# Adaptive-norm stack of feed-forward, Hyena and mLSTM blocks over latent tokens

A Trainium2 kernel in raw Bass, and a series of changes to it. Each change is traced through the code, then its result is given.

The kernel runs feed-forward, Hyena and mLSTM blocks over 256 context and 256 latent tokens. Weights arrive in 172 blocks: SP loads `w_raw`, the scalar engine copies it to `w_hi`, the vector engine subtracts into `w_lo`, and PE multiplies with both, ordered by `w_loaded`, `w_hi_done`, `w_lo_done` and `w_used`. The mLSTM tail handles eight tiles, four heads by two latent halves. PE spreads each head's two gate rows once. For each tile the scalar engine takes exponentials into `pd`, the pool engine masks `score`, and the vector engine builds `pc` in nine steps counted by `a_dve`. PE then transposes `pc`, the scalar engine copies it to `pt`, PE multiplies by `v_tok`, and the result lands in `ht` for its statistics, with semaphores ordering each handover.

## The inputs

The reference program's inputs, by name, type and shape:

~~~text
x: float32 [1, 256, 1024]
c: float32 [1, 1024]
ctx: float32 [1, 256, 1024]
c_ctx: float32 [1024]
ada_w: float32 [2, 1024, 9216]
ada_b: float32 [2, 9216]
norm_g: float32 [2, 3, 1024]
final_g: float32 [1024]
ffn_w_in: float32 [2, 2, 1024, 5632]
ffn_w_out: float32 [2, 2, 2816, 1024]
hy_w_in: float32 [1, 1024, 3072]
hy_b_in: float32 [1, 3072]
hy_conv_w: float32 [1, 3, 3072]
hy_conv_b: float32 [1, 3072]
hy_f_w1: float32 [1, 33, 64]
hy_f_b1: float32 [1, 64]
hy_f_w2: float32 [1, 64, 64]
hy_f_b2: float32 [1, 64]
hy_f_w3: float32 [1, 64, 4096]
hy_f_b3: float32 [1, 4096]
hy_f_freq: float32 [1, 2, 64]
hy_log_decay: float32 [1, 2, 2, 1024]
hy_skip: float32 [1, 2, 1024]
hy_w_out: float32 [1, 1024, 1024]
hy_b_out: float32 [1, 1024]
ml_w_up: float32 [1, 1024, 4096]
ml_conv_w: float32 [1, 3, 2048]
ml_conv_b: float32 [1, 2048]
ml_w_q: float32 [1, 512, 4, 4]
ml_w_k: float32 [1, 512, 4, 4]
ml_w_v: float32 [1, 512, 4, 4]
ml_w_gate: float32 [1, 6144, 16]
ml_b_gate: float32 [1, 16]
ml_norm_g: float32 [1, 2048]
ml_skip: float32 [1, 2048]
ml_w_down: float32 [1, 2048, 1024]
~~~

## The kernel

This version passes the check below. Parts that the changes do not touch are left out, as marked.

~~~python
import math
from contextlib import ExitStack
import numpy as np
import concourse.bass as bass
from concourse import mybir
F32 = mybir.dt.float32
F32R = mybir.dt.float32r
ALU = mybir.AluOpType
ACT = mybir.ActivationFunctionType
P = 128
D = 1024
KT = D // P
CTX = 256
LAT = 256
TOK = CTX + LAT
FF = 2816
FT = FF // P
NFI = FF // 256
NFO = FT // 2
NORM_EPS = 1e-6
BLK = 2048
INNER = 2 * D
HEADS = 4
DH = INNER // HEADS
HT = DH // P
IT = INNER // P
FILT = 64
EMB = 33
BANDS = (EMB - 1) // 2
NSUB = 6
ADA_PAIRS = 6
ALLC, LATC = slice(0, TOK), slice(CTX, TOK)
SEQS = ((slice(0, CTX), 0), (slice(CTX, TOK), 1))
G_FFN = [0, 49, 82, 139]
G_HYIN, G_HYOUT, G_MLUP, G_MLDN = 33, 45, 115, 131
N_BLOCKS = 172
def column_places():
    at, n = {}, 0
    for name, k in (("norm_g", 48), ("final_g", 8), ("hy_b_in", 24), ("hy_conv_w", 72), ("hy_conv_b", 24),
                    ("hy_skip", 16), ("hy_b_out", 8), ("ml_conv_w", 48), ("ml_conv_b", 16), ("ml_norm_g", 16),
                    ("ml_skip", 16), ("ada_b", 144), ("cond", 16), ("f_freq", 2), ("f_b1", 1), ("f_b2", 1),
                    ("b_gate", 4), ("mean_w", 1), ("eps_norm", 1), ("eps_ml", 1), ("eps_filt", 1),
                    ("neg_t", 2), ("tap_mask", 2), ("one", 1), ("cond_sel", 2), ("warm", 1)):
        at[name] = n
        n += k
    return at, n
def build(nc, dram):
    at, n_vec = column_places()
    with ExitStack() as ctx:
        place = [-(-nc.sbuf_base // 64) * 64]
        def fixed(name, shape, dt=F32):
            n = int(np.prod(shape[1:])) * 4
            t = nc.alloc_sbuf_tensor_at(name, shape, dt, offset=place[0])
            place[0] += -(-n // 32) * 32
            return t
        def over(name, shape, offset, dt=F32):
            return nc.alloc_sbuf_tensor_at(name, shape, dt, offset=offset)
        def sem(name):
            return ctx.enter_context(nc.semaphore(name))
# ... lines 60 to 85 left out
        def col(name, i=0, n=1):
            return vec[:, at[name] + i:at[name] + i + n]
# ... lines 88 to 117 left out
        w4 = over("w4", [P, 3, IT, 4], kst_at + 24576)
        v_tok = over("v_tok", [P, 4, INNER], kst_at)
        score = over("score", [P, HEADS, 2, TOK], scr_at)
        xs = over("xs", [P, IT, LAT], scr_at + 16384)
        k_head = over("k_head", [P, HT, TOK], scr_at + 32768)
# ... lines 123 to 130 left out
        row_e = over("row_e", [P, 2, TOK], ada_at + 8192)
        row_g = over("row_g", [P, 2, TOK], ada_at + 12288)
        gsum = over("gsum", [P, TOK], ada_at + 12288)
        mask = over("mask", [P, 2, 2, LAT], act_at)
        pd = [over("pd0", [P, 2, TOK], act_at + 4096), over("pd1", [P, 2, TOK], ada_at + 4096)]
        score_b = over("score_b", [P, HEADS, 2, LAT], tmp_at)
        ht = [over(f"ht{j}", [P, INNER], act_at + 8192 + 16384 * j) for j in range(2)]
        pt = over("pt", [P, 2, 4, P], act_at + 16384)
        pc = over("pc", [P, TOK], act_at + 20480)
        acols = over("acols", [P, 256], act_at + 22528)
        ym = over("ym", [P, IT, LAT], scr_at)
        out_sb = over("out_sb", [P, KT, LAT], scr_at)
        ps = ctx.enter_context(nc.psum_tensor("ps", [P, 8, 512], F32))
        s_const, s_tok, s_pos = sem("const_loaded"), sem("tokens_loaded"), sem("pos_loaded")
        s_mlp, s_w3, s_decay, s_fdft = sem("mlp_loaded"), sem("w3_loaded"), sem("decay_loaded"), sem("filter_dft_loaded")
        s_dft, s_bdt, s_mask, s_out = sem("dft_loaded"), sem("gate_w_loaded"), sem("mask_loaded"), sem("out_stored")
        w_loaded = [sem("w_loaded0"), sem("w_loaded1")]
        w_hi_done, w_lo_done, w_used = sem("w_hi_done"), sem("w_lo_done"), sem("w_used")
# ... lines 149 to 165 left out
        kq_done, kq_evac, v_done, v_evac, qkv_done = (
            sem("kq_done"), sem("kq_evac"), sem("v_done"), sem("v_evac"), sem("qkv_done"))
        sc_done, sc_evac, z_evac = sem("sc_done"), sem("sc_evac"), sem("z_evac")
        sel_done, row_act, row_dve = sem("sel_done"), sem("row_act"), sem("row_dve")
        rcol_done, rcol_ready, bc_done, a_dve, a_exp = (
            sem("rcol_done"), sem("rcol_ready"), sem("bc_done"), sem("a_dve"), sem("a_exp"))
        pt_done, pt_evac, pv_done, pv_evac, stat_done = (
            sem("pt_done"), sem("pt_evac"), sem("pv_done"), sem("pv_evac"), sem("stat_done"))
        hn_std, hn_ready, hnt_done, ym_step = sem("hn_std"), sem("hn_ready"), sem("hnt_done"), sem("ym_step")
        out_ready = sem("out_ready")
        IN_BEFORE = [0, 11, 15, 26, 37, 45]
        OUT_BLOCKS = [G_FFN[0] + 22, G_HYOUT, G_FFN[1] + 22, G_FFN[2] + 22, G_MLDN, G_FFN[3] + 22]
        OUT_N = [NFO, 4, NFO, NFO, 8, NFO]
        NORM_BLOCKS = [0] + [g + n for g, n in zip(OUT_BLOCKS, OUT_N)]
        ROW = {s: i + 1 for i, s in enumerate(
            ("zero", "gsum0", "gsum1", "i0", "f0", "i1", "f1", "lf", "cum0", "cum1", "cum2", "cum3", "g",
             "max0", "max1", "max2", "max3", "m"))}
        PE_F = {s: i + 1 for i, s in enumerate(
            ["mlp0", "mlp1"] + [f"{s}{u}" for u in range(4) for s in ("taps", "re", "im", "sums")])}
        ACT_F = {s: i + 1 for i, s in enumerate(
            ["sin0", "sin1", "decay0", "window0"]
            + [f"{s}{u + (s in ('decay', 'window'))}" for u in range(4)
               for s in ("squares", "decay", "window", "re", "im", "sums") if u < 3 or s not in ("decay", "window")]
            + ["std"])}
        DVE_F = {s: i + 1 for i, s in enumerate(
            ["ones_row"] + [f"arg{g}_{k}" for g in range(2) for k in range(7)]
            + [f"{s}{u}" for u in range(4) for s in ("taps", "sum", "diff", "half", "all")] + ["rstd"])}
        A_STEPS = 9
        R = slice(0, HEADS)
        block = ctx.enter_context(nc.Block())
        @block.sync
        def _(sp):
            def load_w(g, i=0):
                if g >= 2:
                    sp.wait_ge(w_lo_done, g - 1 + 2 * i)
                src = dram["w_stream"][g] if isinstance(i, int) else \
                    dram["w_stream"][bass.ds(g + 2 * i, 1)].rearrange("a p n -> (a p) n")
                sp.dma_start(w_raw[:, g % 2, :], src).then_inc(w_loaded[g % 2], 16)
            def load_pairs(g, n):
                with sp.Fori(0, n) as i:
                    load_w(g, i)
                    load_w(g + 1, i)
            sp.dma_start(fsmall[:], dram["fsmall"]).then_inc(s_mlp, 16)
            sp.dma_start(vec[:], dram["vec"]).then_inc(s_mlp, 16)
            sp.dma_start(w3aug[0:FILT + 1, :], dram["w3aug"]).then_inc(s_w3, 16)
            sp.dma_start(edecay[:], dram["log_decay"].to_broadcast([P, 4096])).then_inc(s_decay, 16)
            sp.dma_start(dft_f[:], dram["dft_f"]).then_inc(s_fdft, 16)
            sp.dma_start(ones[:], dram["ones"]).then_inc(s_const, 16)
            sp.dma_start(ident[:], dram["ident"]).then_inc(s_const, 16)
            sp.wait_ge(f_pe, PE_F["taps0"])
            sp.dma_start(h[:], dram["tokens"]).then_inc(s_tok, 16)
# ... lines 217 to 244 left out
            sp.wait_ge(w_used, G_MLDN)
            sp.dma_start(mask[:], dram["mask"]).then_inc(s_mask, 16)
            load_pairs(133, 19)
            load_w(171)
# ... lines 249 to 252 left out
        def _(pool):
            for s in range(2):
                pool.dma_start(ada_raw[:, s], dram["ada_stream"][s]).then_inc(ada_loaded[s], 16)
            with pool.Fori(1, ADA_PAIRS * NSUB) as q:
                for s in range(2):
                    pool.wait_ge(ada_used, 2 * q - 1 + s)
                    pool.dma_start(ada_raw[:, s],
                                   dram["ada_stream"][bass.ds(2 * q + s, 1)].rearrange("a p k n -> (a p) k n")
                                   ).then_inc(ada_loaded[s], 16)
            pool.wait_ge(s_mask, 16)
            pool.wait_ge(row_dve, ROW["g"])
            for it in range(8):
                hd, jt = it // 2, it % 2
                pool.wait_ge(sc_evac, hd + 1)
                pool.tensor_tensor(score_b[:, hd, jt], score[:, hd, jt, LATC], mask[:, 1, jt], ALU.mult).then_inc(masked, 1)
                pool.wait_ge(masked, 2 * it + 1)
                pool.tensor_tensor(score[:, hd, jt, LATC], score[:, hd, jt, LATC], mask[:, 0, jt],
                                   ALU.mult).then_inc(masked, 1)
        @block.scalar
        def _(act):
            def split_w(g, i=0):
                if g >= N_BLOCKS:
                    return
                act.wait_ge(w_loaded[g % 2], 16 * (g // 2 + 1) + 16 * i)
                if g >= 2:
                    act.wait_ge(w_used, g - 1 + 2 * i)
                act.activation(w_hi[:, g % 2, :], w_raw[:, g % 2, :], ACT.Copy).then_inc(w_hi_done, 1)
# ... lines 280 to 289 left out
            def affine(n, cols):
                act.wait_ge(ada_mods, ADA_PAIRS * n + 2)
                for k in range(KT):
                    act.wait_ge(tn_ready, 8 * n + k + 1)
                    for c, cd in SEQS:
                        if c.start >= cols.start:
                            last = act.activation(act_hi[:, k, c], tn[:, k % 4, c], ACT.Identity,
                                                  bias=mods[:, 24 * n + k, cd:cd + 1])
                    last.then_inc(uhi_ready, 1)
            def ffn_in(f, cols, first_out):
                g0 = G_FFN[f]
                def step(p, i=0):
                    if p > 0 or f > 0:
                        act.wait_ge(mul_done, NFI * f + p + i)
                    act.wait_ge(w_used, g0 + 2 * p + 1 + 2 * i)
                    act.activation(silu_g[:, :, cols], ps[:, 0:2, cols], ACT.Silu).then_inc(silu_done, 1)
                    split_w(g0 + 2 * p + 2, i)
                    if p == NFI - 1:
                        first_out()
                    split_w(g0 + 2 * p + 3, i)
# ... lines 310 to 315 left out
                def split_in(b, i=0):
                    if b < 2:
                        first_ready(act, b)
                    else:
                        act.wait_ge(w_used, g0 + b - 1 + 2 * i)
                    s = 2 * (b % 2)
                    act.activation(act_hi[:, s:s + 2, cols], src(b, i), ACT.Copy).then_inc(in_hi, 1)
                def step(b, i=0):
                    split_w(g0 + b + 2, i)
                    if b + 2 < nb:
                        split_in(b + 2, i)
                def first():
                    split_in(0)
                    split_in(1)
                def rest():
                    loops = (nb - 3) // 2
                    if loops:
                        with act.Fori(0, loops) as i:
                            step(0, i)
                            step(1, i)
                    for b in range(2 * loops, nb - 1):
                        step(b)
# ... lines 338 to 377 left out
            def hidden_tiles(cols):
                return lambda b, i: hidden[:, bass.ds(2 * b + 4 * i, 2), cols]
            def ffn(f, n, cols):
                first, rest = out_proj(n, cols, hidden_tiles(cols), lambda e, b: e.wait_ge(in_free, 2 * f + b + 1))
                ffn_in(f, cols, first)
                rest()
                squares(n + 1, cols)
# ... lines 385 to 429 left out
            for j in range(8):
# ... lines 431 to 445 left out
                for t in range(2):
# ... lines 447 to 450 left out
                    act.wait_ge(v_done, tile + 1)
                    act.activation(v_tok[:, :, tile * P:tile * P + P],
                                   ps[:, 6, :].rearrange("p (a c) -> p a c", a=4), ACT.Copy).then_inc(v_evac, 1)
                if j % 2:
                    act.wait_ge(sc_done, j // 2 + 1)
                    act.activation(score[:, j // 2], ps[:, 4:6, :], ACT.Copy, scale=DH ** -0.5).then_inc(sc_evac, 1)
            act.wait_ge(xs_done, IT)
            def z_step(j, i=0):
                act.wait_ge(w_used, G_MLUP + 9 + j + 2 * i)
                act.activation(zs[:, bass.ds(2 * j + 4 * i, 2), :], ps[:, 2 * (j % 2):2 * (j % 2) + 2, LATC],
                               ACT.Silu).then_inc(z_evac, 1)
                split_w(G_MLUP + 10 + j, i)
            z_step(0)
# ... lines 464 to 473 left out
            act.wait_ge(row_dve, ROW["m"])
            act.activation(row_c[R], row_d[R], ACT.Exp, scale=-1.0).then_inc(row_act, 1)
            act.wait_ge(rcol_done, 1)
            act.activation(acols[:, 0:16], ps[:, 6, 0:16], ACT.Copy, scale=-1.0)
            act.activation(acols[:, 16:32], ps[:, 6, 16:32], ACT.Copy).then_inc(rcol_ready, 1)
            act.wait_ge(rcol_ready, 1)
            def weights(it):
                hd, jt = it // 2, it % 2
                act.wait_ge(bc_done, hd + 1)
                if it >= 2:
                    act.wait_ge(a_dve, A_STEPS * (it - 1))
                for dr in range(2):
                    c = (dr * 2 + jt) * HEADS + hd
                    act.activation(pd[it % 2][:, dr, :], ps[:, 4 - 2 * (hd % 2) + dr, :], ACT.Exp,
                                   bias=acols[:, c:c + 1]).then_inc(a_exp, 1)
            def values(it):
                act.wait_ge(pv_done, it + 1)
                act.activation(ht[it % 2][:, it // 2 * DH:(it // 2 + 1) * DH], ps[:, 7 - 7 * (it % 2), :],
                               ACT.Copy).then_inc(pv_evac, 1)
            weights(0)
            for it in range(8):
                if it >= 2:
                    values(it - 2)
                if it < 7:
                    weights(it + 1)
                act.wait_ge(pt_done, it + 1)
                if it >= 2:
                    act.wait_ge(pv_done, it - 1)
                act.activation(pt[:, it % 2], ps[:, 6 - 5 * (it % 2), :].rearrange("p (a c) -> p a c", a=4),
                               ACT.Copy).then_inc(pt_evac, 1)
            values(6)
            values(7)
            act.wait_ge(stat_done, 16)
            act.activation(acols[:, 152:160], acols[:, 64:80].rearrange("p (a b) -> p a b", b=2)[:, :, 1],
                           ACT.Sqrt, bias=col("eps_ml")).then_inc(hn_std, 1)
            first, rest = out_proj(4, LATC, lambda b, i: ym[:, bass.ds(2 * b + 4 * i, 2), :],
                                   lambda e, b: e.wait_ge(ym_step, 2 * IT))
            first()
            rest()
            squares(5, LATC)
            affine(5, LATC)
            split_w(G_FFN[3] + 1)
            ffn(3, 5, LATC)
        @block.vector
        def _(dve):
            def split_w(g, i=0):
                if g >= N_BLOCKS:
                    return
                dve.wait_ge(w_hi_done, g + 1 + 2 * i)
                dve.tensor_tensor(w_lo[:, g % 2, :], w_raw[:, g % 2, :], w_hi[:, g % 2, :].bitcast(F32),
                                  ALU.subtract).then_inc(w_lo_done, 1)
            def ada_copy(q):
                dve.wait_ge(ada_used, 2 * q + 2)
                if not isinstance(q, int) or q > 0:
                    dve.wait_ge(ada_cols, q)
                dve.tensor_copy(ada_part[:], ps[:, 4, :]).then_inc(ada_evac, 1)
            def ada_bias(q):
                dve.wait_ge(ada_cols, q + 1)
                b = vec[:, bass.ds(at["ada_b"] + 4 * q, 4)].rearrange("p (a b) -> p a b", b=1)
                dve.tensor_tensor(mods[:, bass.ds(4 * q, 4), :], ps[:, 5, 0:8].rearrange("p (a b) -> p a b", b=2),
                                  b.to_broadcast([P, 4, 2]), ALU.add).then_inc(ada_mods, 1)
            def coefs(n):
                dve.wait_ge(ada_mods, ADA_PAIRS * (n + 1))
                g = col("norm_g", 8 * n, 8).rearrange("p (a b) -> p a b", b=1).to_broadcast([P, KT, 2])
                dve.scalar_tensor_tensor(coef_a[:, n], mods[:, 24 * n + 8:24 * n + 16, :], 1.0, g,
                                         ALU.add, ALU.mult).then_inc(coef_ready, 1)
                dve.tensor_scalar(coef_g[:, n], mods[:, 24 * n + 16:24 * n + 24, :], 1.0 if n % 3 == 1 else 0.5,
                                  None, ALU.mult).then_inc(coef_ready, 1)
            def norm(n, cols, final=False, pair=None):
# ... lines 543 to 548 left out
                for t in range(w):
                    last = dve.tensor_scalar(diag[:, t, :], ident[:], cols4[:, 1, t:t + 1], None, ALU.mult)
                last.then_inc(diag_ready, 1)
                dve.wait_ge(rb_ready, n + 1)
                if not final:
                    dve.wait_ge(coef_ready, 2 * n + 2)
                def lo(k):
                    dve.wait_ge(uhi_ready, 8 * n + k + 1)
                    for c, cd in SEQS:
                        if c.start >= cols.start:
                            last = dve.scalar_tensor_tensor(act_lo[:, k, c], tn[:, k % 4, c],
                                                            mods[:, 24 * n + k, cd:cd + 1],
                                                            act_hi[:, k, c].bitcast(F32), ALU.add, ALU.subtract)
                    last.then_inc(u_ready, 1)
# ... lines 563 to 581 left out
            def add_squares(n, m, cols):
                dve.wait_ge(sq_ready, 8 * n + m + 1)
                if m > 1:
                    dve.wait_ge(sq_added, 7 * n + m - 1)
                dve.tensor_tensor(sq_sum[:, cols], sq[:, 0, cols] if m == 1 else sq_sum[:, cols],
                                  sq[:, m % 2, cols], ALU.add).then_inc(sq_added, 1)
            def ffn_in(f, cols, first_out, q0=0, n_ada=0):
# ... lines 589 to 613 left out
                def split_in(b, src, i=0):
                    dve.wait_ge(in_hi, IN_BEFORE[o] + b + 1 + 2 * i)
                    s = 2 * (b % 2)
                    dve.tensor_tensor(act_lo[:, s:s + 2, cols], src(b, i), act_hi[:, s:s + 2, cols].bitcast(F32),
                                      ALU.subtract).then_inc(in_lo, 1)
# ... lines 619 to 624 left out
                def step(b, i=0):
                    split_w(g0 + b + 2, i)
                    if b + 2 < nb:
                        split_in(b + 2, src, i)
                def first():
                    split_in(0, src)
                    split_in(1, src)
# ... lines 632 to 653 left out
            def ffn(f, n, cols, q0=0, n_ada=0):
                first, rest = out_proj(n, cols)
                ffn_in(f, cols, first, q0, n_ada)
                rest()
# ... lines 658 to 666 left out
            X, N = fmlp[0:FILT, 0, :], fmlp[0:FILT, 1, :]
# ... lines 668 to 732 left out
                def c(first):
                    return vec[:, bass.ds(first + tile + per * i, 1)]
# ... lines 735 to 741 left out
            def hy_in(j, i=0):
                for t in range(2):
                    tile = 2 * j + t
                    dve.wait_ge(pad_ready, tile + 1 + 4 * i)
                    dst = hyp[:, bass.ds(tile + 4 * i, 1), :].rearrange("p a (s n) -> p (a s) n", s=2)
                    conv(dst, t, at["hy_conv_w"], 24, at["hy_conv_b"], tile, i, 4, conv_step)
                split_w(G_HYIN + j + 2, i)
            steps = [0]
            def own(ins):
                steps[0] += 1
                ins.then_inc(hy_step, 1)
# ... lines 753 to 817 left out
            for kind in range(3):
                w = w4[:, kind].rearrange("p t (j a) -> p t j a", a=1).to_broadcast([P, IT, 4, 16])
                ins = dve.tensor_tensor(wg4[:, kind], wg4[:, kind], w, ALU.mult)
            ins.then_inc(comb_step, 1)
# ... lines 822 to 858 left out
            dve.wait_ge(sel_done, 2)
            for dr in range(2):
                dve.tensor_scalar(row_i[R, dr], ps[R, 4 + 2 * dr, :], col("b_gate", 2 * dr)[R], None,
                                  ALU.add).then_inc(row_dve, 1)
                dve.tensor_scalar(row_f[R, dr], ps[R, 5 + 2 * dr, :], col("b_gate", 2 * dr + 1)[R], None,
                                  ALU.add).then_inc(row_dve, 1)
            dve.wait_ge(row_act, 3)
            dve.scalar_tensor_tensor(row_f[R], row_f[R], 0.0, row_c[R], ALU.min, ALU.subtract).then_inc(row_dve, 1)
            def scans(out, src, second, op, steps_of):
                dve.wait_ge(row_dve, ROW[steps_of[0]] - 1)
                for dr in range(2):
                    for part, c in enumerate((slice(0, CTX), slice(CTX, TOK))):
                        def view(x):
                            return x[:, ::-1] if dr else x
                        if part == 0:
                            init = 0.0
                        else:
                            init = out[R, dr, CTX - 1:CTX] if dr == 0 else out[R, dr, 0:1]
                            dve.wait_ge(row_dve, ROW[steps_of[2 * dr]])
                        s = view(src[R, dr, c])
                        dve.tensor_tensor_scan(view(out[R, dr, c]), s, zeros if second is None else s, init,
                                               op, op).then_inc(row_dve, 1)
            scans(row_d, row_f, None, ALU.add, ("cum0", "cum1", "cum2", "cum3"))
            dve.wait_ge(row_dve, ROW["cum3"])
            dve.tensor_tensor(row_g[R], row_i[R], row_d[R], ALU.subtract).then_inc(row_dve, 1)
            scans(row_e, row_g, True, ALU.max, ("max0", "max1", "max2", "max3"))
            dve.wait_ge(row_dve, ROW["max3"])
            dve.tensor_tensor(row_d[R], row_d[R], row_e[R], ALU.add).then_inc(row_dve, 1)
            with dve.Fori(0, 3) as i:
                split_w(G_MLUP + 12, i)
                split_w(G_MLUP + 13, i)
            dve.wait_ge(rcol_ready, 1)
            dve.wait_ge(sc_evac, HEADS)
            rc = acols[:, 0:32].rearrange("p (q d j e) -> p q d j e", q=2, d=2, j=2)
            def stats(it):
                dve.wait_ge(pv_evac, it + 1)
                hv = ht[it % 2][:, it // 2 * DH:(it // 2 + 1) * DH]
                dve.bn_stats(acols[:, 104 + 6 * it:110 + 6 * it], hv).then_inc(stat_done, 1)
                dve.wait_ge(stat_done, 2 * it + 1)
                dve.bn_aggr(acols[:, 64 + 2 * it:66 + 2 * it], acols[:, 104 + 6 * it:110 + 6 * it]).then_inc(stat_done, 1)
            for it in range(8):
                hd, jt = it // 2, it % 2
                n = A_STEPS * it
                qn = acols[:, 32 + 2 * it:34 + 2 * it]
                qn_b = acols[:, 168 + it:169 + it]
                rd = acols[:, 48 + 2 * it:50 + 2 * it]
                p = pd[it % 2]
                dve.wait_ge(masked, 2 * it + 2)
                dve.wait_ge(a_exp, 2 * it + 1)
                dve.scalar_tensor_tensor(p[:, 0, :], p[:, 0, :], 1.0, score[:, hd, jt, :], ALU.min, ALU.mult,
                                         accum_out=qn[:, 0:1]).then_inc(a_dve, 1)
                dve.wait_ge(a_exp, 2 * it + 2)
                dve.scalar_tensor_tensor(p[:, 1, 0:CTX], p[:, 1, 0:CTX], 1.0, score[:, hd, jt, 0:CTX], ALU.min, ALU.mult,
                                         accum_out=qn[:, 1:2]).then_inc(a_dve, 1)
                dve.scalar_tensor_tensor(p[:, 1, LATC], p[:, 1, LATC], 1.0, score_b[:, hd, jt], ALU.min, ALU.mult,
                                         accum_out=qn_b).then_inc(a_dve, 1)
                dve.wait_ge(a_dve, n + 3)
                dve.tensor_tensor(qn[:, 1:2], qn[:, 1:2], qn_b, ALU.add).then_inc(a_dve, 1)
                dve.wait_ge(a_dve, n + 4)
                dve.scalar_tensor_tensor(rd, qn, -1.0, qn, ALU.mult, ALU.max).then_inc(a_dve, 1)
                dve.wait_ge(a_dve, n + 5)
                dve.tensor_tensor(rd, rd, rc[:, 1, :, jt, hd], ALU.max).then_inc(a_dve, 1)
                dve.wait_ge(a_dve, n + 6)
                dve.reciprocal(rd, rd).then_inc(a_dve, 1)
                dve.wait_ge(a_dve, n + 7)
                if it > 0:
                    dve.wait_ge(pt_done, it)
                dve.tensor_scalar(pc[:], p[:, 0, :], rd[:, 0:1], None, ALU.mult).then_inc(a_dve, 1)
                dve.wait_ge(a_dve, n + 8)
                dve.scalar_tensor_tensor(pc[:], p[:, 1, :], rd[:, 1:2], pc[:], ALU.mult, ALU.add).then_inc(a_dve, 1)
                if it >= 2:
                    stats(it - 2)
            stats(6)
            stats(7)
            dve.wait_ge(hn_std, 1)
            dve.reciprocal(acols[:, 160:168], acols[:, 152:160]).then_inc(hn_ready, 1)
            dve.wait_ge(hn_ready, 1)
            dve.wait_ge(pv_evac, 8)
            for it in range(8):
                hv = ht[it % 2][:, it // 2 * DH:(it // 2 + 1) * DH]
                dve.tensor_scalar(hv, hv, acols[:, 64 + 2 * it:65 + 2 * it], acols[:, 160 + it:161 + it],
                                  ALU.subtract, ALU.mult).then_inc(hn_ready, 1)
            dve.wait_ge(z_evac, 8)
            for ct in range(IT):
                dve.wait_ge(hnt_done, ct + 1)
                dve.scalar_tensor_tensor(ym[:, ct, :], ps[:, 6 + ct % 2, 0:256], col("ml_norm_g", ct), xs[:, ct, :],
                                         ALU.mult, ALU.add).then_inc(ym_step, 1)
                dve.wait_ge(ym_step, 2 * ct + 1)
                dve.tensor_tensor(ym[:, ct, :], ym[:, ct, :], zs[:, ct, :], ALU.mult).then_inc(ym_step, 1)
            first, rest = out_proj(4, LATC)
            first()
            rest()
            norm(5, LATC)
            split_w(G_FFN[3] + 1)
            ffn(3, 5, LATC)
            norm(6, LATC, final=True)
        @block.tensor
        def _(pe):
            def product(out, w, x, start, stop):
                (wh, wl), (xh, xl) = w, x
                pe.matmul(out, wh, xh, start=start, stop=False)
                pe.matmul(out, wh, xl, start=False, stop=False)
                return pe.matmul(out, wl, xh, start=False, stop=stop)
            def in_block(g, i, bank, cols, norm_n=None, frees=False):
# ... lines 963 to 966 left out
                for k in range(KT):
                    if norm_n is not None:
                        pe.wait_ge(u_ready, 8 * norm_n + k + 1)
                    for t in range(2):
                        c = slice(t * P, t * P + P)
                        mm = product(ps[:, bank + t, cols], (wh[:, k, c], wl[:, k, c]),
                                     (act_hi[:, k, cols], act_lo[:, k, cols]), k == 0, k == KT - 1)
                    if frees and k in (1, 3):
                        mm.then_inc(in_free, 1)
                mm.then_inc(w_used, 1)
            def ada_half(q, s, block_done=False):
                if s == 0 and (not isinstance(q, int) or q > 0):
                    pe.wait_ge(ada_evac, q)
                pe.wait_ge(ada_loaded[s], 16 * q + 16)
                for k in range(4):
                    mm = pe.matmul(ps[32 * k:32 * k + 32, 4, :], cond_pad[:, 4 * s + k, :], ada_raw[:, s, k, :],
                                   start=s == 0, stop=s == 1)
                    if k == 0 and block_done:
                        mm.then_inc(w_used, 1)
                mm.then_inc(ada_used, 1)
            def ada_pair(q):
                ada_half(q, 0)
                ada_half(q, 1)
            def ada_turn(q):
                pe.wait_ge(ada_evac, q + 1)
                if not isinstance(q, int) or q > 0:
                    pe.wait_ge(ada_mods, q)
                for t in range(4):
                    mm = pe.matmul(ps[:, 5, 2 * t:2 * t + 2], ada_part[:, t * P:t * P + P], col("cond_sel", 0, 2),
                                   start=True, stop=True)
                mm.then_inc(ada_cols, 1)
            def square_sums(n, cols, block_done=False):
                pe.wait_ge(sq_added, 7 * n + KT - 1)
                for t in range((cols.stop - cols.start) // P):
                    c = slice(cols.start + t * P, cols.start + t * P + P)
                    mm = pe.matmul(ps[:, 0, t:t + 1], sq_sum[:, c], col("mean_w"), start=True, stop=True)
                    if block_done:
                        mm.then_inc(w_used, 1)
                        block_done = False
                mm.then_inc(ss_done, 1)
            def rms_rows(n, cols):
                pe.wait_ge(diag_ready, n + 1)
                w = (cols.stop - cols.start) // P
                pe.matmul(ps[:, 6, cols], ones[:], diag[:, 0:w, :], start=True, stop=True).then_inc(rb_ready, 1)
            def chain(n, cols, pair=None, block_done=True):
                if pair is not None:
                    if n > 0:
                        pe.wait_ge(h_ready, 8 * n + 5)
                    ada_half(pair, 0, block_done)
                square_sums(n, cols, pair is None and block_done)
                rms_rows(n, cols)
                if pair is not None:
                    ada_half(pair, 1)
            def ffn_in(f, n, cols, q0=0, n_ada=0, turned=None):
                g0 = G_FFN[f]
                def step(p, i=0, ada=False):
                    if p > 0:
                        pe.wait_ge(silu_done, NFI * f + p + i)
                    in_block(g0 + 2 * p, i, 0, cols, n if p == 0 else None)
                    if p == 0 and turned is not None:
                        ada_turn(turned)
# ... lines 1028 to 1048 left out
                def operands(b):
                    s, sw = b % 2, (g0 + b) % 2
                    wh = w_hi[:, sw, :].rearrange("p (k c) -> p k c", c=D)
                    wl = w_lo[:, sw, :].rearrange("p (k c) -> p k c", c=D)
                    return lambda k, m: ((wh[:, k, m * P:m * P + P], wl[:, k, m * P:m * P + P]),
                                         (act_hi[:, 2 * s + k, cols], act_lo[:, 2 * s + k, cols]))
# ... lines 1055 to 1084 left out
            pe.matmul(ps[0:FILT, 2, 0:256], fsmall[0:EMB, 0:FILT], fsmall[0:EMB, FILT:FILT + 256],
                      start=True, stop=True).then_inc(f_pe, 1)
            pe.wait_ge(cond_ready, 1)
            ada_pair(0)
            pe.wait_ge(f_act, ACT_F["sin0"])
            pe.matmul(ps[0:FILT, 2, 0:256], fsmall[0:FILT, FILT + 256:FILT + 320], fmlp[0:FILT, 2, :],
                      start=True, stop=True).then_inc(f_pe, 1)
            ada_turn(0)
            def taps(u):
# ... lines 1094 to 1139 left out
            def hy_in(j, i=0):
                if j >= 2:
                    pe.wait_ge(pad_ready, 2 * j - 2 + 4 * i)
                in_block(G_HYIN + j, i, 2 * (j % 2), ALLC, 1 if j == 0 else None)
# ... lines 1144 to 1149 left out
            def turn(st):
                o, s, c = st // 4, st // 2 % 2, st % 2
                if o == 0:
                    pe.wait_ge(conv_step, 24 if st else 72)
                else:
                    pe.wait_ge(z_done, st - 3)
# ... lines 1156 to 1176 left out
            def inverse(st):
                pe.wait_ge(pw_done, st + 1)
                if st > 0:
                    pe.wait_ge(z_done, st)
                for ct in range(4):
                    for q in range(4):
                        mm = pe.matmul(ps[:, 4 + ct // 2, ct % 2 * 256:ct % 2 * 256 + 256],
                                       zf[:, st % 2, q, ct * P:ct * P + P], dft_i[:, q // 2, q % 2, :],
                                       start=q == 0, stop=q == 3)
                mm.then_inc(inv_done, 1)
# ... lines 1187 to 1197 left out
            def up(j):
                if 2 <= j <= 9:
                    pe.wait_ge(xm_ready, 2 * j - 2)
                in_block(G_MLUP + j, 0, 2 * (j % 2), ALLC if j < 8 else LATC, 4 if j == 0 else None)
            pe.wait_ge(comb_step, 4)
            def qkv(j):
                for t in range(2):
                    tile = 2 * j + t
                    hd, ht_i = tile // HT, tile % HT
                    b = bd[:, hd % 2, ht_i]
                    if ht_i == 0:
                        pe.wait_ge(bd_loaded[hd % 2], 16 * (hd // 2 + 1))
                        if hd > 0:
                            pe.wait_ge(sc_evac, hd)
                    pe.wait_ge(xc_ready, tile + 1)
                    if tile > 0:
                        pe.wait_ge(kq_evac, tile)
                    pe.matmul(ps[:, 5, 0:LAT], b[:, 0], xc[:, t, LATC], start=True, stop=True)
                    pe.matmul(ps[:, 4, :], b[:, 1], xc[:, t, :], start=True, stop=True).then_inc(kq_done, 1)
                    if tile > 0:
                        pe.wait_ge(v_evac, tile)
                    for s in range(4):
                        n0 = 1 + (s % 2) * P
                        mm = pe.matmul(ps[:, 6, s * P:s * P + P], pad[:, t, s // 2, n0:n0 + P], b[:, 2],
                                       start=True, stop=True)
                    mm.then_inc(v_done, 1)
                    pe.matmul(ps[0:16, 7, :], w_comb[:, tile, 0, :], xc[:, t, :], start=tile == 0, stop=tile == IT - 1,
                              skip_group_check=True)
                    pe.matmul(ps[32:48, 7, :], w_comb[:, tile, 1, :], pad[:, t, :, 1:257], start=tile == 0,
                              stop=tile == IT - 1, skip_group_check=True).then_inc(qkv_done, 1)
            up(0)
            for j in range(8):
                up(j + 1)
                qkv(j)
                if j % 2:
                    hd = j // 2
                    pe.wait_ge(kq_evac, HT * (hd + 1))
                    for jt in range(2):
                        for k in range(HT):
                            mm = pe.matmul(ps[:, 4 + jt, :], q_head[:, k, jt * P:jt * P + P], k_head[:, k, :],
                                           start=k == 0, stop=k == HT - 1)
                    mm.then_inc(sc_done, 1)
            up(9)
            pe.wait_ge(row_dve, ROW["gsum1"])
            pe.wait_ge(sc_evac, HEADS)
            pe.wait_ge(v_evac, IT)
            for g in range(2):
                if g == 1:
                    pe.wait_ge(sel_done, 1)
                for r in range(4):
                    a = slice(32 * g, 32 * g + 16)
                    mm = pe.matmul(ps[R, 4 + r, :], ident[a, 32 * g + 4 * r:32 * g + 4 * r + 4], gsum[a, :],
                                   start=g == 0, stop=g == 1)
                mm.then_inc(sel_done, 1)
            def z_block(j, i):
                pe.wait_ge(z_evac, j - 1 + 2 * i)
                in_block(G_MLUP + 8 + j, i, 2 * (j % 2), LATC)
            with pe.Fori(0, 3) as i:
                z_block(2, i)
                z_block(3, i)
            pe.wait_ge(row_act, 4)
            for q, rows in enumerate((row_e, row_c)):
                for dr in range(2):
                    for jt in range(2):
                        o0 = ((q * 2 + dr) * 2 + jt) * HEADS
                        mm = pe.transpose(ps[:, 6, o0:o0 + HEADS], rows[R, dr, CTX + jt * P:CTX + jt * P + P],
                                          ident[R, 0:HEADS])
            mm.then_inc(rcol_done, 1)
            pe.wait_ge(z_evac, 8)
            def spread(hd):
                if hd >= 2:
                    pe.wait_ge(a_exp, 4 * (hd - 1))
                for dr in range(2):
                    mm = pe.matmul(ps[:, 4 - 2 * (hd % 2) + dr, :], ident[R, hd:hd + 1].to_broadcast([HEADS, P]),
                                   row_g[R, dr, :], start=True, stop=True)
                mm.then_inc(bc_done, 1)
            def turn_p(it):
                pe.wait_ge(a_dve, A_STEPS * (it + 1))
                if it >= 2:
                    pe.wait_ge(pt_evac, it - 1)
                elif it == 0:
                    pe.wait_ge(rcol_ready, 1)
                for q in range(4):
                    mm = pe.transpose(ps[:, 6 - 5 * (it % 2), q * P:q * P + P], pc[:, q * P:q * P + P], ident[:])
                mm.then_inc(pt_done, 1)
            spread(0)
            spread(1)
            turn_p(0)
            for it in range(8):
                hd = it // 2
                if it < 7:
                    turn_p(it + 1)
                if it % 2 and hd < 2:
                    spread(hd + 2)
                pe.wait_ge(pt_evac, it + 1)
                if it >= 2:
                    pe.wait_ge(pv_evac, it - 1)
                for q in range(4):
                    mm = pe.matmul(ps[:, 7 - 7 * (it % 2), :], pt[:, it % 2, q, :], v_tok[:, q, hd * DH:(hd + 1) * DH],
                                   start=q == 0, stop=q == 3)
                mm.then_inc(pv_done, 1)
            for ct in range(IT):
                pe.wait_ge(hn_ready, 3 + 2 * (ct // HT))
                if ct >= 2:
                    pe.wait_ge(ym_step, 2 * (ct - 2) + 1)
                for jt in range(2):
                    mm = pe.transpose(ps[:, 6 + ct % 2, jt * P:jt * P + P], ht[jt][:, ct * P:ct * P + P], ident[:])
                mm.then_inc(hnt_done, 1)
            out_proj(4, LATC, 0)
            ffn_in(3, 5, LATC)
            out_proj(5, LATC, 0)
def constants():
    f = np.float32
    n = CTX
    t = np.arange(n, dtype=f)
    t_norm = (t / f(n - 1)).astype(f)
    bands = np.linspace(1e-4, BANDS - 1, BANDS, dtype=f)
    ang = ((f(2.0 * math.pi / n) * t)[:, None] * bands[None, :]).astype(f)
    feats = np.concatenate([t_norm[:, None], np.cos(ang), -np.sin(ang)], axis=-1).astype(f)
    theta = np.pi * (2 * np.arange(n)[None, :] + 1) * np.arange(n)[:, None] / (2 * n)
    fwd = np.stack([np.cos(theta), -np.sin(theta)]).reshape(2, 2, P, n).transpose(2, 0, 1, 3)
# ... lines 1319 to 1331 left out
def lay_out(x, c, ctx, c_ctx, ada_w, ada_b, norm_g, final_g, ffn_w_in, ffn_w_out, hy_w_in, hy_b_in, hy_conv_w,
# ... lines 1333 to 1338 left out
    def in_blocks(w):
        return w.reshape(KT, P, -1, 256).transpose(2, 1, 0, 3).reshape(-1, P, BLK)
    def out_blocks(w):
        return w.reshape(-1, 2, P, D).transpose(0, 2, 1, 3).reshape(-1, P, BLK)
    def ffn_blocks(layer, half):
        w = in_blocks(ffn_w_in[layer, half])
        pairs = np.stack([w[:NFI], w[NFI:]], axis=1).reshape(2 * NFI, P, BLK)
        return [pairs, out_blocks(ffn_w_out[layer, half])]
# ... lines 1347 to 1354 left out
    def put(name, a, i=0):
        a = np.asarray(a).reshape(-1, P).T
        vec[:, at[name] + i:at[name] + i + a.shape[1]] = a
    def by_part(a):
        return np.asarray(a).reshape(-1, 3, D)[:, hy_order]
# ... lines 1360 to 1375 left out
    vec[:FILT, at["f_b2"]] = hy_f_b2[0]
    vec[:HEADS, at["b_gate"]:at["b_gate"] + 4] = np.asarray(ml_b_gate)[0].reshape(4, HEADS).T
    vec[:, at["mean_w"]] = 1.0 / D
    vec[:, at["eps_norm"]] = NORM_EPS
# ... lines 1380 to 1393 left out
    def diagonal(w):
        w = np.asarray(w)[0].reshape(IT, 32, 4, 4)
        out = np.zeros((IT, 32, 4, 32, 4), f)
        for b in range(32):
            out[:, b, :, b, :] = w[:, b]
        return out.reshape(IT, P, P)
# ... lines 1400 to 1411 left out
def kernel(**inputs):
# ... lines 1413 to 1416 left out
    dram = {k: nc.dram_tensor(k + "_dram", a.shape, mybir.dt.from_np(a.dtype), kind="ExternalInput").ap()
            for k, a in arrays.items()}
    dram["out"] = nc.dram_tensor("out_dram", (P, KT, LAT), F32, kind="ExternalOutput").ap()
# ... lines 1420 to 1424 left out
~~~

## The check

Each version is built for the chip and then run in the instruction-level simulator with its race detector on. The run must end, and the outputs must be finite and agree with the reference within bounds. A version can fail by a data race (a PSUM bank conflict among them), a semaphore race, a deadlock, NaN or inf, wrong values, a read of memory that it has not written, or a refusal by the build. The simulator fills memory that was never written with NaN and refuses most reads of bytes that still belong to an earlier tile.

## Change 1, to the kernel above

~~~diff
--- before.py
+++ after.py
@@ -492,8 +492,6 @@
                                ACT.Copy).then_inc(pv_evac, 1)
             weights(0)
             for it in range(8):
-                if it >= 2:
-                    values(it - 2)
                 if it < 7:
                     weights(it + 1)
                 act.wait_ge(pt_done, it + 1)
@@ -501,7 +499,8 @@
                     act.wait_ge(pv_done, it - 1)
                 act.activation(pt[:, it % 2], ps[:, 6 - 5 * (it % 2), :].rearrange("p (a c) -> p a c", a=4),
                                ACT.Copy).then_inc(pt_evac, 1)
-            values(6)
+                if it > 0:
+                    values(it - 1)
             values(7)
             act.wait_ge(stat_done, 16)
             act.activation(acols[:, 152:160], acols[:, 64:80].rearrange("p (a b) -> p a b", b=2)[:, :, 1],
@@ -887,6 +886,7 @@
             with dve.Fori(0, 3) as i:
                 split_w(G_MLUP + 12, i)
                 split_w(G_MLUP + 13, i)
+            dve.wait_ge(s_mask, 16)
             dve.wait_ge(rcol_ready, 1)
             dve.wait_ge(sc_evac, HEADS)
             rc = acols[:, 0:32].rearrange("p (q d j e) -> p q d j e", q=2, d=2, j=2)
@@ -926,9 +926,8 @@
                 dve.tensor_scalar(pc[:], p[:, 0, :], rd[:, 0:1], None, ALU.mult).then_inc(a_dve, 1)
                 dve.wait_ge(a_dve, n + 8)
                 dve.scalar_tensor_tensor(pc[:], p[:, 1, :], rd[:, 1:2], pc[:], ALU.mult, ALU.add).then_inc(a_dve, 1)
-                if it >= 2:
-                    stats(it - 2)
-            stats(6)
+                if it > 0:
+                    stats(it - 1)
             stats(7)
             dve.wait_ge(hn_std, 1)
             dve.reciprocal(acols[:, 160:168], acols[:, 152:160]).then_inc(hn_ready, 1)
~~~

The change runs `values` and `stats` one pass behind the loop instead of two, `values` now following the `pt` copy, and adds a vector-engine wait on `s_mask`. Two things are to be checked: whether the waits on `pv_done`, `pv_evac`, `a_dve` and `pt_evac` form no cycle in the new order, and whether `s_mask` reaches 16 without work that the vector engine issues after that wait.

In pass `it` the scalar queue holds `weights(it + 1)`, the `pt` copy that brings `pt_evac` to `it + 1`, then `values(it - 1)`, which waits for `pv_done` of `it`. That count is PE's product of pass `it - 1`. It needs `pt_evac` of `it` and `pv_evac` of `it - 2`, both from earlier scalar passes, and stands behind `turn_p(it)`, which needs `a_dve` of `9 * (it + 1)`. The vector engine's ninth step of pass `it` supplies that ahead of `stats(it - 1)`, whose wait is `pv_evac` of `it`. `weights(it + 1)` needs `a_dve` of `9 * it` and a `bc_done` that PE raises before its loop or by its pass `it - 2`. Each wait points at work queued earlier, so no circle closes.

SP loads `mask` after `sp.wait_ge(w_used, G_MLDN)`, a count of 131. The vector loop before the new wait ends with block 132, whose `split_w` waits for `w_hi_done` of 133. The scalar split of block 132 itself waits for `w_used` of 131. SP's condition is therefore met before the vector engine reaches the new wait.

Verdict: it passes the check.

Result: the version passed the check.

## Change 2, on top of change 1

~~~diff
--- before.py
+++ after.py
@@ -886,7 +886,6 @@
             with dve.Fori(0, 3) as i:
                 split_w(G_MLUP + 12, i)
                 split_w(G_MLUP + 13, i)
-            dve.wait_ge(s_mask, 16)
             dve.wait_ge(rcol_ready, 1)
             dve.wait_ge(sc_evac, HEADS)
             rc = acols[:, 0:32].rearrange("p (q d j e) -> p q d j e", q=2, d=2, j=2)
~~~

The change removes the vector engine's own wait on `s_mask` ahead of its loop over the eight score tiles. Two things are to be checked: whether the wait on `masked` keeps every vector read of `score` and `score_b` behind the masking products that read `mask`, and whether the remaining waits order vector writes to `pc` and `acols` after earlier uses of the `act_at` bytes.

The pool engine alone reads `mask`, and `pool.wait_ge(s_mask, 16)` stands ahead of all its products. For tile `it` it writes `score_b` and then the latent columns of `score`, each adding 1 to `masked`. The vector pass opens with `dve.wait_ge(masked, 2 * it + 2)`, the count after both products of that tile. The context columns it also reads were copied before `dve.wait_ge(sc_evac, HEADS)` passed. Every vector read therefore follows the load of `mask` through `masked`.

`mask` takes 4096 bytes from `act_at`, `pc` takes 2048 from offset 20480, and `acols` takes 1024 from 22528, so the load touches neither. Earlier PE reads of `act_hi` and `act_lo` end with the `z_block` loop. The transposes behind it raise `rcol_done`, and the TensorE page of the Trainium skill states that matmuls complete in program order. The scalar engine waits for `rcol_done` before it raises `rcol_ready`, which `dve.wait_ge(rcol_ready, 1)` still requires. The version it starts from held these orders without help from the removed line.

Verdict: it passes the check.

Result: the version passed the check.

## Change 3, to the kernel above

~~~diff
--- before.py
+++ after.py
@@ -1263,38 +1263,29 @@
                         mm = pe.transpose(ps[:, 6, o0:o0 + HEADS], rows[R, dr, CTX + jt * P:CTX + jt * P + P],
                                           ident[R, 0:HEADS])
             mm.then_inc(rcol_done, 1)
-            pe.wait_ge(z_evac, 8)
-            def spread(hd):
-                if hd >= 2:
-                    pe.wait_ge(a_exp, 4 * (hd - 1))
-                for dr in range(2):
-                    mm = pe.matmul(ps[:, 4 - 2 * (hd % 2) + dr, :], ident[R, hd:hd + 1].to_broadcast([HEADS, P]),
-                                   row_g[R, dr, :], start=True, stop=True)
-                mm.then_inc(bc_done, 1)
-            def turn_p(it):
+            for it in range(8):
+                hd, jt = it // 2, it % 2
+                if jt == 0:
+                    if hd > 0:
+                        pe.wait_ge(a_dve, A_STEPS * (it - 1) + 2)
+                    for dr in range(2):
+                        mm = pe.matmul(ps[:, 4 + dr, :], ident[R, hd:hd + 1].to_broadcast([HEADS, P]), row_g[R, dr, :],
+                                       start=True, stop=True)
+                    mm.then_inc(bc_done, 1)
                 pe.wait_ge(a_dve, A_STEPS * (it + 1))
-                if it >= 2:
-                    pe.wait_ge(pt_evac, it - 1)
-                elif it == 0:
+                if it > 0:
+                    pe.wait_ge(pt_evac, it)
+                else:
                     pe.wait_ge(rcol_ready, 1)
-                for q in range(4):
-                    mm = pe.transpose(ps[:, 6 - 5 * (it % 2), q * P:q * P + P], pc[:, q * P:q * P + P], ident[:])
+                for s in range(4):
+                    mm = pe.transpose(ps[:, 6, s * P:s * P + P], pc[:, s * P:s * P + P], ident[:])
                 mm.then_inc(pt_done, 1)
-            spread(0)
-            spread(1)
-            turn_p(0)
-            for it in range(8):
-                hd = it // 2
-                if it < 7:
-                    turn_p(it + 1)
-                if it % 2 and hd < 2:
-                    spread(hd + 2)
                 pe.wait_ge(pt_evac, it + 1)
-                if it >= 2:
-                    pe.wait_ge(pv_evac, it - 1)
-                for q in range(4):
-                    mm = pe.matmul(ps[:, 7 - 7 * (it % 2), :], pt[:, it % 2, q, :], v_tok[:, q, hd * DH:(hd + 1) * DH],
-                                   start=q == 0, stop=q == 3)
+                if it > 0:
+                    pe.wait_ge(pv_evac, it)
+                for s in range(4):
+                    mm = pe.matmul(ps[:, 7, :], pt[:, it % 2, s, :], v_tok[:, s, hd * DH:(hd + 1) * DH],
+                                   start=s == 0, stop=s == 3)
                 mm.then_inc(pv_done, 1)
             for ct in range(IT):
                 pe.wait_ge(hn_ready, 3 + 2 * (ct // HT))
~~~

The change merges `spread` and `turn_p` into one tensor-engine loop that uses fixed PSUM banks 4 to 7 and handles one tile per pass. Two things are to be checked: whether PE raises each `bc_done` that `weights(it + 1)` awaits before PE itself waits on the `pt_evac` that follows it, and whether PE writes the banks that `weights`, the `pt` copy and `values` read.

In the new loop PE raises `bc_done` only where `jt == 0`, so the second increment comes in pass 2. The scalar engine issues `weights(it + 1)` ahead of the `pt` copy of pass `it`. Its pass 0 runs `weights(1)`, which needs `bc_done` of 1, and brings `pt_evac` to 1. Its pass 1 starts with `weights(2)`, where `hd` is 1 and `act.wait_ge(bc_done, hd + 1)` needs 2. Meanwhile PE's pass 1 writes the transposes, brings `pt_done` to 2 and waits at `pe.wait_ge(pt_evac, it + 1)` for 2. That increment belongs to the copy behind `weights(2)`, and `bc_done` of 2 belongs to PE's pass 2. The circle is closed with both counts at 1.

The banks hold a second fault. PE always writes 4 and 5, 6 and 7. `weights` reads 2 and 3 for odd heads, the `pt` copy reads bank 1 for odd tiles, and `values` reads bank 0 for odd tiles. The first such read is in `weights(2)`, behind the wait that never passes, so the deadlock is met first.

Verdict: it deadlocks.

Result: the version deadlocked.

~~~text
DeadlockException: Deadlock detected!
simulate(): machine quiescent with 12 timeline(s) still parked — deadlock:
  Core 0: ACT waits for PE, PE waits for ACT.
  The program has branches, so an instruction said to be still to come may never run.
  Core 0: ACT is stuck at I-1416 (EventSemaphore, just before kernel.py:487): bc_done (Sem177) is 1 and must be >= 2. PE I-8179 (Matmult, kernel.py:1272) would add 1, but comes 6 instructions after I-8172, where PE is stuck; 2 more instructions would add to it.
  Core 0: PE is stuck at I-8172 (EventSemaphore, just before kernel.py:1287): pt_evac (Sem181) is 1 and must be >= 2. ACT I-1420 (Activation, kernel.py:502) would add 1, but comes 3 instructions after I-1416, where ACT is stuck; 6 more instructions would add to it.
[cut]
~~~
